# A change to a kernel

A Trainium2 kernel in Tile. Each change is traced through the code before it is run; then its result is given, and at the end why.

## The inputs

From the reference program:

~~~python
D_MODEL = 2048
BATCH = 1
SEQ = 256
DEPTH = 1
N_BRANCH = 4
BRANCH_W = 512
ML_HEADS = 4
ML_DQK = 64
ML_DV = 128
ML_CHUNK = 128
ML_CONV = 3
ATT_WINDOW = (128, 512, 2048)
ATT_DIL = (1, 4, 16)
ATT_NGROUP = 3
ATT_HEADS = 8
ATT_DH = 64
ATT_W = ATT_NGROUP * ATT_HEADS * ATT_DH
SG_CHUNK = 128
SG_GROUPS = 4
SG_DG = BRANCH_W // SG_GROUPS
POOL_WINDOWS = (2, 4, 8, 16)
POOL_DG = BRANCH_W // len(POOL_WINDOWS)
N_EGROUPS = 4
EXP_PER_GROUP = 8
N_EXPERTS = N_EGROUPS * EXP_PER_GROUP
TOP_K = 2
D_EXPERT = 512
MOE_BLOCK = 128
ALPHA = (2.0 * DEPTH) ** 0.25
BETA = (8.0 * DEPTH) ** -0.25
LN_EPS = 1e-5
NEG = -1e30
IN_SIZES = (ML_HEADS * ML_DQK, ML_HEADS * ML_DQK, ML_HEADS * ML_DV, ML_HEADS * ML_DV, 2 * 2 * ML_HEADS,
            ATT_W, ATT_W, ATT_W, BRANCH_W, BRANCH_W, BRANCH_W)
D_IN = sum(IN_SIZES)
IN_SPLITS = tuple(int(c) for c in np.cumsum(IN_SIZES)[:-1])
kernel_name = "hybrid_bidir_mlstm_dilattn_sgmlp_pool_hmoe"
_first_inputs = setup_inputs
~~~

The reference program's inputs, by name, type and shape:

~~~text
x: float32 [1, 256, 2048]
w_in: float32 [1, 2048, 7696]
ml_conv_w: float32 [1, 3, 512]
ml_gate_b: float32 [1, 2, 2, 4]
ml_norm_w: float32 [1, 512]
sg_ln_g: float32 [1, 512]
sg_ln_b: float32 [1, 512]
sg_w: float32 [1, 4, 128, 128]
sg_b: float32 [1, 4, 128]
pool_w: float32 [1, 4, 128, 128]
pool_scale: float32 [1, 512]
w_gate: float32 [1, 2048, 8192]
b_gate: float32 [1, 8192]
w_branch: float32 [1, 4, 512, 2048]
w_out: float32 [1, 2048, 2048]
ln1_g: float32 [1, 2048]
ln1_b: float32 [1, 2048]
w_router_group: float32 [1, 2048, 4]
b_router_group: float32 [1, 4]
w_router_expert: float32 [1, 2048, 32]
b_router_expert: float32 [1, 32]
w_exp_gate: float32 [1, 32, 2048, 512]
w_exp_up: float32 [1, 32, 2048, 512]
w_exp_down: float32 [1, 32, 512, 2048]
ln2_g: float32 [1, 2048]
ln2_b: float32 [1, 2048]
~~~

## The kernel

This version passes the check below. Parts that the changes do not touch are left out, as marked.

~~~python
from contextlib import ExitStack
from itertools import count
import concourse.bass as bass
import concourse.tile as tile
from concourse import mybir
from concourse.bass import ds
from concourse.masks import make_identity
from concourse._compat import with_exitstack
F32 = mybir.dt.float32
F32R = mybir.dt.float32r
I32 = mybir.dt.int32
BF = mybir.dt.bfloat16
AF = mybir.ActivationFunctionType
OP = mybir.AluOpType
AX = mybir.AxisListType.X
PSUM = bass.MemoryType.PSUM
P = 128
T = 256
D = 2048
KT = D // P
NB = 4
NE = 32
CAP = 64
DE = 512
ALPHA = 2.0 ** 0.25
EPS = 1e-5
NEG = -1e30
MQ, MV, MO, AQ, AK, AV, SU, SV, PP = 0, 512, 1024, 1552, 3088, 4624, 6160, 6672, 7184
KC = 2
RAWN, SPLN = 6, 3
IN_ORDER = [MQ, MV, MO, SU, SV, PP] + [c + 512 * g for c in (AV, AK, AQ) for g in range(3)]
MIXERS = 0, 2, 3, 1
RINGS, LATE, RESIDUAL = (5, 8, 3, 1, 1), 8, 3
TURN = (0, 5), (1, 8), (2, 1), (3, 1), (2, 2), (4, 1)
LAST = (0, 512), (512, 512), (1024, 512), (1536, 256), (1792, 256)
EARLY = 25, 40, 3
AHEAD = (0, 6, 12), (0, 6, 12), (0, 8), ()
WARM, START = 5, 40
@with_exitstack
def kernel_body(ctx: ExitStack, tc: tile.TileContext, a, out):
    nc = tc.nc
    V, S, G, PE = nc.vector, nc.scalar, nc.gpsimd, nc.tensor
    def pool(name, bufs=1, **kw):
        return ctx.enter_context(tc.tile_pool(name=name, bufs=bufs, **kw))
    loads_in_order = ExitStack()
    loads_in_order.enter_context(tc.manual_schedule(engines={mybir.EngineType.SP}))
# ... lines 47 to 50 left out
    splp = dense.enter_context(tc.tile_pool(name="splp", bufs=SPLN))
    rawp = dense.enter_context(tc.tile_pool(name="rawp", bufs=RAWN))
    bigm = dense.enter_context(tc.tile_pool(name="bigm", bufs=1))
    big = bigx.enter_context(tc.tile_pool(name="big", bufs=1))
    pacc = pool("pacc", 2, space=PSUM)
    psm = pool("psm", 4, space=PSUM)
    def big_tile(tag, dt, name):
        return big.tile([P, 4096], dt, tag=tag, name=name)
    def mid_tile(tag, dt, name):
        return bigm.tile([P, 12 * T if tag[-1] == "a" else 4 * T + 8], dt, tag=tag, name=name)
    def sm(name):
        return psm.tile([P, 512], F32, tag="sm", name=name)
    def acc2(name):
        return pacc.tile([P, 1024], F32, tag="acc", name=name)
    bg = []
    def tick():
        while bg:
            try:
                next(bg[0])
                return
            except StopIteration:
                bg.pop(0)
    def drain():
        while bg:
            tick()
    zeros = splp.tile([P, P], mybir.dt.bfloat16, tag="lo", name="zeros")
# ... lines 77 to 81 left out
    xl = big_tile("b2", F32R, "xl").rearrange("p (k t) -> p k t", k=KT)
    def split(hi, lo, src):
        S.activation(hi, src, AF.Copy)
        V.tensor_tensor(lo, src, hi.bitcast(F32), op=OP.subtract)
    def load_x(k0, n):
        r = rawp.tile([P, n, T], F32, tag="raw", name="xraw")
        nc.sync.dma_start(r, a["xT"].rearrange("(p k) t -> p k t", p=P)[:, k0:k0 + n])
        split(xh[:, k0:k0 + n], xl[:, k0:k0 + n], r)
    def load_split(view, k0, c0, xload=False):
        w = 512
        r = rawp.tile([P, KC, w], F32, tag="raw", name="wraw")
        h = splp.tile([P, KC, w], F32R, tag="hi", name="whi")
        l = splp.tile([P, KC, w], F32R, tag="lo", name="wlo")
# ... lines 95 to 100 left out
        if xload and k0 == KT - 2 * KC:
            started.append(G.tensor_copy(glob.tile([1, 1], F32, name="mark"), r[0:1, 0, 0:1]).ins)
# ... lines 103 to 121 left out
    def side_load(dst, src):
        with tc.issue_after(started[0]):
            nc.gpsimd.dma_start(dst, src)
    def next_block():
        while len(ready) < SPLN - 1:
            spec = next(blocks, None)
            if spec is None:
                break
            ready.append(load_split(*spec))
        return ready.pop(0)
# ... lines 132 to 174 left out
    ident = glob.tile([P, P], F32, name="ident")
    epsc = glob.tile([P, 1], F32, name="epsc")
    cols = glob.tile([P, 116], F32, name="cols")
# ... lines 178 to 181 left out
    wr = glob.tile([P, KT, 36], F32, name="wr")
    wrs = glob.tile([P, 2, 36], F32, name="wrs")
    g1k = glob.tile([P, KT], F32, name="g1k")
    b1k = glob.tile([P, KT], F32, name="b1k")
    rbias = glob.tile([1, 36], F32, name="rbias")
    def constants():
# ... lines 188 to 190 left out
        rows = rawp.tile([116, P], F32, tag="raw", name="rows")
# ... lines 192 to 198 left out
        pt = sm("pt_cols")
        PE.transpose(pt[:, :116], rows, ident[:116, :116])
        V.tensor_copy(cols, pt[:, :116])
    def router_constants():
# ... lines 203 to 210 left out
        ones = rawp.tile([P, P], F32, tag="raw", name="ones")
        G.memset(ones, 1.0)
        wtmp = rawp.tile([P, KT, 36], F32, tag="raw", name="wtmp")
# ... lines 214 to 219 left out
        pt = sm("pt_rs")
# ... lines 221 to 226 left out
    vap = pool_x.enter_context(tc.tile_pool(name="vap", bufs=1, side="right"))
    va = vap.tile([P, 3, 2, 512], F32, name="va")
    mixx = ExitStack()
    mix = mixx.enter_context(tc.tile_pool(name="mix", bufs=1, side="right"))
# ... lines 231 to 238 left out
    def conv_silu():
        for m in range(4):
            V.tensor_scalar(qk[:, m], qkp[:, m, 0:256], convw[:, m:m + 1], None, op0=OP.mult)
            for j in (1, 2):
                V.scalar_tensor_tensor(qk[:, m], qkp[:, m, j:j + 256], convw[:, 4 * j + m:4 * j + m + 1], qk[:, m],
                                       op0=OP.mult, op1=OP.add)
            yield
        S.activation(m5[:, 1032:2056], m5[:, 1032:2056], AF.Silu)
        V.tensor_scalar(m5[:, 1032:1544], m5[:, 1032:1544], 0.125, None, op0=OP.mult)
    NR = 64
    rt_ = lambda n: mix.tile([NR, T], F32, tag=n, name=n)
    gs = mix.tile([16, T], F32, name="gs")
    wgr = mix.tile([P, KT, 16], F32, name="wgr")
    wgs = mix.tile([P, KT, 48], F32R, name="wgs")
# ... lines 253 to 259 left out
        pg = sm("ps_gates")
# ... lines 261 to 267 left out
    acol = mix.tile([P, 2, NR], F32, name="acol")
    fcol = mix.tile([P, 2, NR], F32, name="fcol")
    def mlstm():
        zi, zf = rt_("zi"), rt_("zf")
        gb = mix.tile([NR, 2], F32, name="gb")
# ... lines 273 to 284 left out
        S.activation(e, e, AF.Exp, scale=-1.0)
        V.tensor_scalar(w, e, 1.0, None, op0=OP.add)
        yield
        S.activation(y, w, AF.Ln)
        V.tensor_scalar(w, w, 1.0, None, op0=OP.subtract)
        V.tensor_scalar(den, w, 0.0, None, op0=OP.is_equal)
        V.tensor_tensor(w, w, den, op=OP.add)
        yield
        V.tensor_tensor(y, y, den, op=OP.add)
        V.reciprocal(w, w)
        V.tensor_tensor(y, y, w, op=OP.mult)
        V.tensor_tensor(y, y, e, op=OP.mult)
        yield
        lf = den
        V.scalar_tensor_tensor(lf, zf, 0.0, y, op0=OP.min, op1=OP.subtract)
# ... lines 300 to 304 left out
        on = rt_("e")
        G.memset(on, 1.0)
        bc = rt_("w")
        V.tensor_tensor_scan(bc, on, fl2, 0.0, op0=OP.mult, op1=OP.add)
        aa = zi2
        V.tensor_tensor(aa, zi2, bc, op=OP.subtract)
        yield
        mm = rt_("y")
        V.tensor_tensor_scan(mm, aa, aa, 0.0, op0=OP.max, op1=OP.max)
        flr = rt_("fl2")
        V.tensor_tensor(flr, bc, mm, op=OP.add)
        S.activation(flr, flr, AF.Exp, scale=-1.0)
# ... lines 317 to 322 left out
        nm2 = mix.tile([P, T], F32R, name="nm2")
        twohot = mix.tile([P, NR], F32R, name="twohot")
# ... lines 325 to 333 left out
        stat = mix.tile([P, 8, 6], F32, name="stat")
        mv = mix.tile([P, 8, 2], F32, name="mv")
        sT, pT = {}, {}
        def weights(h, d):
            if d == 0:
# ... lines 339 to 343 left out
                sT[h] = mix.tile([P, 2, T], F32, tag="sT", name="sT", bufs=2)
# ... lines 345 to 348 left out
            for s in range(2):
                lo, hi = (s * P, T) if d == 0 else (0, (s + 1) * P)
                e1 = mix.tile([P, T], F32, tag="e1", name="e1", bufs=4)
# ... lines 352 to 359 left out
        def values(h, d):
# ... lines 361 to 368 left out
            for t in range(2):
                o = psn[:, t * 129:(t + 1) * 129]
                dn = mix.tile([P, 1], F32, tag="dn", name="dn", bufs=4)
# ... lines 372 to 389 left out
        rstd = mix.tile([P, 8], F32, name="rstd")
# ... lines 391 to 397 left out
        for h in range(4):
# ... lines 399 to 402 left out
            yt = mix.tile([P, T], F32, tag="yt", name="yt", bufs=2)
            V.scalar_tensor_tensor(yt, pt[:, :T], mlnw[:, h:h + 1], so[:, h], op0=OP.mult, op1=OP.mult)
            split(yh[:, 0, h], yl[:, 0, h], yt)
    sgw = mix.tile([P, 4, P], F32, name="sgw")
    sgr = {n: mix.tile([P, 512], F32, name=n) for n in ("sg_ln_g", "sg_ln_b", "sg_b")}
    def sg_constants():
        side_load(sgw, a["sg_wT"])
        for n, dst in sgr.items():
            r = rawp.tile([1, 512], F32, tag="raw", name="sgrow")
            side_load(r, a[n].rearrange("(o c) -> o c", o=1))
            G.partition_broadcast(dst, r)
            yield
    def spatial_gating():
        sstat = mix.tile([P, 2, 6], F32, name="sstat")
        smv = mix.tile([P, 2, 2], F32, name="smv")
        srs = mix.tile([P, 2], F32, name="srs")
# ... lines 419 to 429 left out
        for g in range(4):
# ... lines 431 to 433 left out
            yt = mix.tile([P, T], F32, tag="yt", name="yt", bufs=2)
# ... lines 435 to 439 left out
    pw = mix.tile([P, 4, P], F32, name="pw")
    pp = mix.tile([P, 4, 272], F32, name="pp")
    def pooling():
        ti = mix.tile([P, T], F32, name="ti")
        with tc.issue_after(started[0]):
            G.iota(ti, pattern=[[1, T]], base=0, channel_multiplier=0, allow_small_or_imprecise_dtypes=True)
        for g in range(4):
            h = 1 << g
            cnt = mix.tile([P, T], F32, tag="cnt", name="cnt")
            ct = mix.tile([P, T], F32, tag="ct", name="ct")
# ... lines 450 to 455 left out
            while w < 2 * h:
                n -= w
                nx = mix.tile([P, 272], F32, tag="win", name="win", bufs=2)
# ... lines 459 to 461 left out
            dd = mix.tile([P, T], F32, tag="ct", name="dd")
# ... lines 463 to 467 left out
            yt = mix.tile([P, T], F32, tag="yt", name="yt", bufs=2)
# ... lines 469 to 497 left out
    def v_rows(g, vT):
        for s in range(2):
            pt = sm("pt_v")
            for m in range(4):
                PE.transpose(pt[:, m * P:(m + 1) * P], vT[:, m, s * P:(s + 1) * P], ident)
            S.activation(va[:, g, s], pt, AF.Copy)
            yield
    for g in range(3):
        ps = dense_T(KT, xh, xl)
        vT = rawp.tile([P, 4, T], F32, tag="raw", name="vT")
# ... lines 508 to 513 left out
    att = attx.enter_context(tc.tile_pool(name="att", bufs=1, side="right", reuse_waits="tile"))
    jrow = att.tile([P, T], F32, name="jrow")
    nd = att.tile([P, 2, 512], F32, name="nd")
    icol = att.tile([P, 2], F32, name="icol")
    def distances():
# ... lines 519 to 521 left out
        pt = sm("pt_j")
# ... lines 523 to 527 left out
        for s in range(2):
            dist = att.tile([P, T], F32, tag="yta", name="dist", bufs=2)
# ... lines 530 to 534 left out
            dint = att.tile([P, P], I32, tag="dint", name="dint", bufs=2)
            V.tensor_copy(dint, dist[:, s * P:(s + 1) * P])
            for g, msk in ((1, 3), (2, 15)):
                o = nd[:, s, T + P * (g - 1):T + P * g]
                dm = att.tile([P, P], I32, tag="dint", name="dm", bufs=2)
                V.tensor_scalar(dm, dint, msk, None, op0=OP.bitwise_and)
                dmf = att.tile([P, P], F32, tag="sc", name="dmf", bufs=2)
# ... lines 542 to 548 left out
    qa, ka = (bigm.tile([P, 12, T], F32, tag=tag, name=nm) for tag, nm in (("m5a", "qa"), ("m6a", "ka")))
    q2 = [bigm.tile([P, 3, T], F32R, tag=tag, name="q2") for tag in ("m5b", "m6b")]
    k2 = att.tile([P, 2, 3, 2, T], F32R, name="k2")
# ... lines 552 to 561 left out
    def attention():
        sc, pT = {}, {}
        def parts(hp):
            S.activation(q2[0], qa[:, hp:12:4], AF.Copy)
            G.tensor_tensor(q2[1], qa[:, hp:12:4], q2[0].bitcast(F32), op=OP.subtract)
            for j in range(2):
                pr = slice(64 * j, 64 * j + 64)
                S.activation(k2[pr, 0, :, j], ka[pr, hp:12:4], AF.Copy)
                G.tensor_tensor(k2[pr, 1, :, j], ka[pr, hp:12:4], k2[pr, 0, :, j].bitcast(F32), op=OP.subtract)
        def scores(hp, s):
# ... lines 572 to 581 left out
            for j in range(2):
                slope = 2.0 ** (-(2 * hp + j + 1) / 3.0)
                t = att.tile([P, 512], F32, tag="sc", name="sc", bufs=2)
# ... lines 585 to 588 left out
                st = att.tile([P, 4], F32, tag="st", name="st", bufs=4)
# ... lines 590 to 594 left out
        def turn(hp, s, j):
            if s == 0:
                pT[hp, j] = att.tile([P, 2, 512], F32, tag="pT", name="pT", bufs=3)
            ptp = sm("pt_p")
            for b in range(4):
                PE.transpose(ptp[:, b * P:(b + 1) * P], sc[hp, s, j][:, b * P:(b + 1) * P], ident)
            S.activation(pT[hp, j][:, s], ptp, AF.Copy)
        def outputs(hp):
            po = sm("ps_o")
            blocks = [(0, 0, None), (0, 1, None)] + [(g, s, s) for g in (1, 2) for s in range(2)]
            for i, (g, kt, s) in enumerate(blocks):
                b = kt if g == 0 else g + 1
                for j in range(2):
                    h = 2 * hp + j
                    pr = slice(64 * j, 64 * j + 64)
                    o = po[pr, :T].rearrange("p (s q) -> p s q", s=2) if s is None else po[pr, s * P:(s + 1) * P]
                    src = pT[hp, j][:, :, b * P:(b + 1) * P] if s is None else pT[hp, j][:, s, b * P:(b + 1) * P]
                    PE.matmul(o, va[:, g, kt, 64 * h:64 * h + 64], src, start=(i == 0), stop=(i >= 4),
                              skip_group_check=True)
            yt = att.tile([P, T], F32, tag="yta", name="yta", bufs=2)
# ... lines 615 to 618 left out
        yield
        for i in range(len(units) + 1):
            if i < len(units):
                scores(*units[i])
                yield
                if i % 2 and i < 7:
                    parts(units[i][0] + 1)
            if i:
# ... lines 627 to 629 left out
                if i % 2 == 0:
                    outputs(units[i - 1][0])
                    yield
    rings, x1p, xk_p, ys_p, xe_p, hs_p, ex_p = [], [], [], [], [], [], []
    w1v = a["w_exp_gate"].rearrange("e (p k) f -> e p (k f)", p=P)
    w3v = a["w_exp_up"].rearrange("e (p k) f -> e p (k f)", p=P)
    w2v = a["w_exp_down"].rearrange("e (p k) c -> e p k c", p=P)
    def expert_loads():
        for p in range(NE // 2):
            for wv in (w1v, w3v):
                for k0 in range(0, KT, 4):
                    for j in range(2):
                        yield wv[2 * p + j][:, k0 * DE:(k0 + 4) * DE]
            if p == NE // 2 - 1:
                for c, w in LAST:
                    for j in range(2):
                        yield w2v[2 * p + j][:, :, c:c + w]
# ... lines 647 to 653 left out
    def places():
        turn = [i for i in TURN for i in [i[0]] * i[1]]
        index = (i for i in count() if i not in (15, 19, 20))
        slot = lambda i: rings[i].tile([P, 2048], F32, tag="er", name="er")
        for i in turn:
            n = next(index)
            if n == 16:
                yield 15, ys_p[0].tile([P, 2048], F32, tag="ys", name="er_ys")
            yield n, slot(i)
        for s in range(2):
            yield 19 + s, x1p[0].tile([P, D], F32, tag=f"x1{s}", name="er_x1")
        while True:
            for i in turn:
                yield next(index), slot(i)
    place = places()
    def prefetch():
        i, t = next(place)
        src = loads[i]
        nc.sync.dma_start(t if len(src.shape) == 2 else t[:, :src.shape[1] * src.shape[2]].rearrange("p (k c) -> p k c", k=src.shape[1]), src)
        loaded[i] = t
    def eload():
        while used[0] not in loaded:
            prefetch()
        used[0] += 1
        return loaded.pop(used[0] - 1)
    def early():
        for i in range(EARLY[1]):
            if i >= EARLY[0] and (i - EARLY[0]) % EARLY[2] == 0:
                prefetch()
            yield
    def quarters(t):
        return [t[:, q * 4 * T:(q + 1) * 4 * T].rearrange("p (k t) -> p k t", k=4) for q in range(t.shape[1] // (4 * T))]
    bg.append(attention())
    gat = att
    for db in range(4):
        mer = gat.tile([P, 4 * T], F32, tag="mer", name="mer")
        for i, n in enumerate(MIXERS):
            ps = dense_T(KT, xh, xl)
            sig = gat.tile([P, 4 * T], F32, tag="sig", name="sig")
            for m in range(4):
                e = n * 16 + db * 4 + m
                S.activation(sig[:, m * T:(m + 1) * T], ps[:, m * T:(m + 1) * T], AF.Sigmoid, bias=bgate[:, e:e + 1])
            if db == 0 and n == 1:
                drain()
            ps = dense_T(4, yh[:, n], yl[:, n])
            if i == 0:
                V.tensor_tensor(mer, sig, ps, op=OP.mult)
            else:
                V.tensor_tensor(sig, sig, ps, op=OP.mult)
                V.tensor_tensor(mer, mer, sig, op=OP.add)
# ... lines 704 to 707 left out
        if db == 0:
            attx.close()
            pool_x.close()
            rings.append(pool("ring_e", RINGS[0], side="right", reuse_waits="tile"))
            gatx = ExitStack()
            gat = gatx.enter_context(tc.tile_pool(name="gat", bufs=1, side="right", reuse_waits="tile"))
        if db == 2:
            bg.append(early())
    drain()
    gatx.close()
    bigx.close()
    x1p.append(pool("x1p", side="right", reuse_waits="tile"))
    rings.append(pool("ring_a", RINGS[1], side="right", reuse_waits="tile"))
    x1 = [x1p[0].tile([P, D], F32, tag=f"x1{s}", name="x1") for s in range(2)]
    def bcast_row(dst, src, row):
        nc.gpsimd.dma_start(row, src.rearrange("(o c) -> o c", o=1))
        G.partition_broadcast(dst, row)
    stat = glob.tile([P, 2, 5, 6], F32, name="lstat")
    def ln_stats(s):
        mv = glob.tile([P, 2], F32, tag="lmv", name="lmv", bufs=2)
        rs = glob.tile([P, 2], F32, tag="lrs", name="lrs", bufs=2)
        V.bn_aggr(mv, stat[:, s, 0:4])
        S.activation(rs[:, 0:1], mv[:, 1:2], AF.Sqrt, bias=epsc)
        V.reciprocal(rs[:, 0:1], rs[:, 0:1])
        V.scalar_tensor_tensor(rs[:, 1:2], mv[:, 0:1], -1.0, rs[:, 0:1], op0=OP.mult, op1=OP.mult)
        return mv, rs
    wrp = ExitStack()
    wrt = wrp.enter_context(tc.tile_pool(name="wrt", bufs=1))
    wr2 = wrt.tile([P, 12, 72], F32R, name="wr2")
    split(wr2[:, :, 0:36], wr2[:, :, 36:72], wr[:, 0:12])
    stack = glob.tile([72, 36], F32, name="stack")
    V.tensor_tensor(stack, ident[0:72, 0:36], ident[0:72, 36:72], op=OP.add)
    pl, pl2 = sm("ps_lg"), sm("ps_lg2")
    last = [None]
    def router_products(c):
        yield
        for j in range(0, 4, 2):
            pt = sm("pt_x1")
            for i in range(2):
                for s in range(2):
                    k = 4 * c + j + i
                    PE.transpose(pt[:, i * T + s * P:i * T + (s + 1) * P], x1[s][:, k * P:(k + 1) * P], ident)
            xt = rawp.tile([P, 2, 2, T], F32R, tag="raw", name="x1T")
            split(xt[:, 0], xt[:, 1], pt.rearrange("p (k t) -> p k t", k=2))
# ... lines 752 to 757 left out
        if c == 2:
            S.activation(glob.tile([P, 1], F32, tag="warm", name="warm"), stat[:, 0, 2, 1:2], AF.Sqrt, bias=epsc, scale=0.0)
            lgt = rawp.tile([72, T], F32, tag="raw", name="lgt")
            S.activation(lgt, pl2[0:72, :T], AF.Copy)
            yield
            for s in range(2):
                PE.matmul(pl[:, 36 * s:36 * s + 36], lgt[:, s * P:(s + 1) * P], stack, start=(s == 0), stop=False,
                          skip_group_check=True)
    def last_router_products(s):
        pt = sm("pt_x1")
        for i in range(4):
            PE.transpose(pt[:, i * P:(i + 1) * P], x1[s][:, (12 + i) * P:(13 + i) * P], ident)
        xt = splp.tile([P, 512], F32, tag="lo", name="x1T")
        S.activation(xt, pt, AF.Copy)
        for i in range(4):
            last[0] = PE.matmul(pl[:, 36 * s:36 * s + 36], xt[:, i * P:(i + 1) * P], wr[:, 12 + i],
                                start=False, stop=(i == 3), skip_group_check=True)
    for c in range(4):
        cc = slice(512 * c, 512 * (c + 1))
        for s in range(2):
            nc.gpsimd.dma_start(x1[s][:, cc], a["x"][s * P:(s + 1) * P, cc])
        ps = dense_N(KT, mh, ml, lambda k0: prefetch() if k0 in AHEAD[c] else None, halves=c == 3)
        for s in range(2):
            V.scalar_tensor_tensor(x1[s][:, cc], x1[s][:, cc], ALPHA, ps[s] if c == 3 else ps[:, 512 * s:512 * (s + 1)],
                                   op0=OP.mult, op1=OP.add)
            V.bn_stats(stat[:, s, c], x1[s][:, cc])
            if c == 3:
                last_router_products(s)
        if c < 3:
            bg.append(router_products(c))
    wrp.close()
    mvs, rss = zip(*(ln_stats(s) for s in range(2)))
    dense.close()
    xk_p.append(pool("xkp", reuse_waits="tile"))
    ys_p.append(pool("ysp", reuse_waits="tile"))
    rings.append(pool("ring_b", RINGS[2], reuse_waits="tile"))
    xe_p.append(pool("xep", reuse_waits="tile"))
    hs_p.append(pool("hsp", reuse_waits="tile"))
    for i, n in enumerate(RINGS[3:]):
        rings.append(pool(f"ring_c{i}", n, reuse_waits="tile"))
    rt = pool("rt", 1, reuse_waits="tile")
    ex_p.append(pool("ex", 1, reuse_waits="tile"))
    iv = rt.tile([P, NE], F32, name="iv")
    i64 = rt.tile([P, CAP], F32, name="i64")
    onesb = rt.tile([P, P], BF, name="onesb")
    upper = rt.tile([P, P], BF, name="upper")
    G.iota(iv, pattern=[[1, NE]], base=-64, channel_multiplier=0, allow_small_or_imprecise_dtypes=True)
    G.iota(i64, pattern=[[1, CAP]], base=1, channel_multiplier=0, allow_small_or_imprecise_dtypes=True)
    G.memset(onesb, 1.0)
    G.affine_select(upper, onesb, pattern=[[1, P]], compare_op=OP.is_gt, fill=0.0, base=0, channel_multiplier=-1)
    lg = rt.tile([P, 2, 36], F32, name="lg")
    for s in range(2):
        V.scalar_tensor_tensor(lg[:, s], pl[:, s * 36:(s + 1) * 36], rss[s][:, 0:1], wrs[:, 1], op0=OP.mult, op1=OP.add)
    xk = xk_p[0].tile([P, 2, KT, P], F32, name="xk")
    for k in range(0, KT, 4):
        for s in range(2):
            S.activation(xk[:, s, k:k + 4], x1[s].rearrange("p (q k) -> p k q", k=KT)[:, k:k + 4], AF.Identity,
                         bias=rss[s][:, 1:2], scale=rss[s][:, 0:1])
    r1 = lambda n: rt.tile([P, 2, 1], F32, name=n)
    def first_max(src, n, nm):
        mx, ix = r1("mx" + nm), r1("ix" + nm)
        eq = rt.tile([P, 2, n], F32, name="eq" + nm)
        V.tensor_reduce(mx, src, axis=AX, op=OP.max)
        for s in range(2):
            V.scalar_tensor_tensor(eq[:, s], src[:, s], mx[:, s], iv[:, :n], op0=OP.is_equal, op1=OP.mult)
        V.tensor_reduce(ix, eq, axis=AX, op=OP.min)
        return mx, ix
    products_in_order = ExitStack()
    products_in_order.enter_context(tc.manual_schedule(engines={mybir.EngineType.PE}))
    wrf = wr.rearrange("p k c -> p (k c)")
    junk = sm("junk")
    for i in range(WARM):
        PE.matmul(junk, wrf[:, 0:P], wrf[:, 0:512], start=True, stop=True)
    def keep_clock(t):
        PE.matmul(junk[0:2 * NE], t.rearrange("p s e -> p (s e)"), wrf[:, 0:512], start=True, stop=True)
    gmx, gix = first_max(lg[:, :, 0:4], 4, "g")
    gneg = rt.tile([P, 2, 4], F32, name="gneg")
    for s in range(2):
        V.tensor_scalar(gneg[:, s], iv[:, :4], gix[:, s], NEG, op0=OP.not_equal, op1=OP.mult)
    le = rt.tile([P, 2, NE], F32, name="le")
    V.tensor_tensor(le.rearrange("p s (g e) -> p s g e", g=4), lg[:, :, 4:36].rearrange("p s (g e) -> p s g e", g=4),
                    gneg[:, :, :, None].to_broadcast([P, 2, 4, 8]), op=OP.add)
    keep_clock(le)
    mx1, ix1 = first_max(le, NE, "a")
    oh1 = rt.tile([P, 2, NE], F32, name="oh1")
    V.tensor_tensor(oh1, iv[:, None, :].to_broadcast([P, 2, NE]), ix1.to_broadcast([P, 2, NE]), op=OP.is_equal)
    keep_clock(oh1)
    le2 = rt.tile([P, 2, NE], F32, name="le2")
    V.scalar_tensor_tensor(le2, oh1, 4.0 * NEG, le, op0=OP.mult, op1=OP.add)
    keep_clock(le2)
    mx2, ix2 = first_max(le2, NE, "b")
    asg = rt.tile([P, 2, NE], BF, name="asg")
    for s in range(2):
# ... lines 851 to 855 left out
    pos = rt.tile([P, 2, NE], F32, name="pos")
    V.scalar_tensor_tensor(pos.rearrange("p s e -> p (s e)"), pp_[:, 0:64], 1.0, asg.rearrange("p s e -> p (s e)"),
                           op0=OP.add, op1=OP.mult)
    wts = rt.tile([P, 2, NE], F32, name="wts")
    cnt = rt.tile([1, NE + 1], I32, name="cnt")
    def route_weights():
        pe4 = rt.tile([P, 2, 4], F32, name="pe4")
        V.tensor_tensor(pe4, lg[:, :, 0:4], gmx.to_broadcast([P, 2, 4]), op=OP.subtract)
        S.activation(pe4, pe4, AF.Exp)
        psel = r1("psel")
        V.tensor_reduce(psel, pe4, axis=AX, op=OP.add)
        V.reciprocal(psel, psel)
        ex, w1s, w2s = r1("ex"), r1("w1s"), r1("w2s")
        V.tensor_tensor(ex, mx2, mx1, op=OP.subtract)
        S.activation(ex, ex, AF.Exp)
        V.tensor_scalar(w1s, ex, 1.0, None, op0=OP.add)
        V.reciprocal(w1s, w1s)
        V.tensor_tensor(w2s, ex, w1s, op=OP.mult)
        V.tensor_tensor(w1s, w1s, psel, op=OP.mult)
        V.tensor_tensor(w2s, w2s, psel, op=OP.mult)
# ... lines 876 to 879 left out
        for s in range(2):
            PE.matmul(pc[:, 0:NE], onesb, asg[:, s], start=(s == 0), stop=(s == 1))
        V.tensor_copy(cnt[:, 0:NE], pc[0:1, 0:NE])
        V.tensor_reduce(cnt[:, NE:NE + 1], pc[0:1, 0:NE], axis=AX, op=OP.max)
    lnrow = wrf[0:16, 0:512]
    for j, k in enumerate(("ln1_g", "ln1_b", "ln2_g", "ln2_b")):
        nc.gpsimd.dma_start(lnrow[4 * j:4 * j + 4], a[k].rearrange("(m c) -> m c", c=512))
    def ln_row(r):
        pg = sm("ps_ln")
        PE.matmul(pg, ident[:16, r:r + 1].to_broadcast([16, P]), lnrow, start=True, stop=True)
        return pg
    gb2 = [], []
    b2 = a["ln2_b"].rearrange("(o c) -> o c", o=1)
    def ln2_scale():
        while len(loads) - 1 not in loaded:
            prefetch()
        for b in gb2:
            b.append(next(place)[1])
        nc.sync.dma_start(gb2[1][0], b2.to_broadcast([P, D]))
        for c in range(4):
            S.activation(gb2[0][0][:, 512 * c:512 * (c + 1)], ln_row(8 + c), AF.Copy)
            yield
    def residual():
        for c in range(4):
            cc = slice(512 * c, 512 * (c + 1))
            pg = ln_row(c)
            for s in range(2):
                pr = sm("ps_r")
                V.scalar_tensor_tensor(pr.rearrange("p (q k) -> p q k", k=KT),
                                       xk[:, s, :, 32 * c:32 * (c + 1)].rearrange("p k q -> p q k"), ALPHA,
                                       pg.rearrange("p (q k) -> p q k", k=KT), op0=OP.mult, op1=OP.mult)
                V.tensor_tensor(acc[s][:, cc], acc[s][:, cc], pr, op=OP.add)
            yield
            pg = ln_row(4 + c)
            for s in range(2):
                V.scalar_tensor_tensor(acc[s][:, cc], pg, ALPHA, acc[s][:, cc], op0=OP.mult, op1=OP.add)
            yield
    def affine(i, o, src, k):
        if i % 2:
            return S.activation(o, src, AF.Identity, bias=b1k[:, k:k + 1], scale=g1k[:, k:k + 1])
        return V.tensor_scalar(o, src, g1k[:, k:k + 1], b1k[:, k:k + 1], op0=OP.mult, op1=OP.add)
    def late_block(e, b):
        pcol = ex_p[0].tile([P, 2, 2], F32, tag="pcol", name="pcol")
        V.tensor_scalar(pcol[:, 0, :, None], pos[:, :, ds(e, 1)], float(b * CAP), None, op0=OP.subtract)
        V.tensor_copy(pcol[:, 1, :, None], wts[:, :, ds(e, 1)])
        oh = ex_p[0].tile([P, 2, CAP], F32, tag="oh", name="oh_l", bufs=2)
        ow = ex_p[0].tile([P, 2, CAP], F32, tag="ow", name="ow_l")
        for s in range(2):
            V.tensor_scalar(oh[:, s], i64, pcol[:, 0, s:s + 1], None, op0=OP.is_equal)
            V.tensor_scalar(ow[:, s], oh[:, s], pcol[:, 1, s:s + 1], None, op0=OP.mult)
        xe = rings[2].tile([P, KT, CAP], F32, tag="er", name="xe_l")
        for k in range(0, KT, 8):
            pd = sm("ps_dl")
            for j in range(8):
                for s in range(2):
                    PE.matmul(pd[:, j * CAP:(j + 1) * CAP], xk[:, s, k + j], oh[:, s], start=(s == 0), stop=(s == 1))
            for j in range(8):
                affine(k // 8, xe[:, k + j], pd[:, j * CAP:(j + 1) * CAP], k + j)
        gu = acc2("gu_l")
        for wv, o0 in ((w1v, 0), (w3v, 512)):
            for k0 in range(0, KT, 2):
                wt = rings[2].tile([P, 1024], F32, tag="er", name="er_l")
                nc.sync.dma_start(wt, wv[ds(e, 1), :, k0 * DE:(k0 + 2) * DE].rearrange("e p f -> (e p) f"))
                for k in range(2):
                    PE.matmul(gu[:CAP, o0:o0 + 512], xe[:, k0 + k], wt[:, k * DE:(k + 1) * DE],
                              start=(k0 + k == 0), stop=(k0 + k == KT - 1))
        hst = hs_p[0].tile([P, 2, DE], F32, tag="hs", name="hs_l")
        hs = hst[:, 0]
        S.activation(hs[:CAP], gu[:CAP, 0:512], AF.Silu)
        V.tensor_tensor(hs[:CAP], hs[:CAP], gu[:CAP, 512:1024], op=OP.mult)
        hsk = hs[:CAP].rearrange("p (f k) -> p k f", k=4)
        pt = sm("pt_l")
        for k in range(4):
            PE.transpose(pt[:, k * CAP:(k + 1) * CAP], hsk[:, k], ident[:CAP, :CAP])
        hT = hst[:, 1, :4 * CAP].rearrange("p (k c) -> p k c", k=4)
        V.tensor_copy(hT.rearrange("p k c -> p (k c)"), pt[:, :4 * CAP])
        pt = sm("pt_l2")
        for s in range(2):
            PE.transpose(pt[:CAP, s * P:(s + 1) * P], ow[:, s], ident)
        cb = ex_p[0].tile([P, 2 * P], F32, tag="cb", name="cb_l")
        V.tensor_copy(cb[:CAP], pt[:CAP, :2 * P])
        for hf in range(2):
            py = acc2("py_l")
            for k in range(4):
                wt = rings[2].tile([P, 1024], F32, tag="er", name="er_l")
                nc.sync.dma_start(wt, w2v[ds(e, 1), :, k, hf * 1024:(hf + 1) * 1024].rearrange("e p c -> (e p) c"))
                for c in range(2):
                    PE.matmul(py[:CAP, c * 512:(c + 1) * 512], hT[:, k], wt[:, c * 512:(c + 1) * 512],
                              start=(k == 0), stop=(k == 3))
            ys = rings[2].tile([P, 1024], F32, tag="er", name="ys_l")
            V.tensor_copy(ys[:CAP], py[:CAP])
            for s in range(2):
                for c in range(2):
                    pc = sm("ps_cl")
                    PE.matmul(pc, cb[:CAP, s * P:(s + 1) * P], ys[:CAP, c * 512:(c + 1) * 512], start=True, stop=True)
                    o = acc[s][:, hf * 1024 + c * 512:hf * 1024 + (c + 1) * 512]
                    V.tensor_tensor(o, o, pc, op=OP.add)
    def dispatch(p):
        oh = ex_p[0].tile([P, 2, 2, CAP], F32, tag="oh", name="oh", bufs=2)
        eg = slice(2 * p, 2 * p + 2)
        V.tensor_tensor(oh, i64[:, None, None, :].to_broadcast([P, 2, 2, CAP]),
                        pos[:, :, eg, None].to_broadcast([P, 2, 2, CAP]), op=OP.is_equal)
        xe = xe_p[0].tile([P, KT, 2, CAP], F32, tag="xe", name="xe")
        return xe, oh
    def dispatch_part(p, k):
        xe, oh = keep[p]
        pd = sm("ps_d")
        for j in range(4):
            for s in range(2):
                PE.matmul(pd[:, j * P:(j + 1) * P], xk[:, s, k + j], oh[:, s].rearrange("p e c -> p (e c)"),
                          start=(s == 0), stop=(s == 1))
        for j in range(4):
            affine(k // 4, xe[:, k + j].rearrange("p e c -> p (e c)"), pd[:, j * P:(j + 1) * P], k + j)
    def gate_up(p, beside):
        gu = acc2("gu")
        for i, o0 in enumerate((0, 512)):
            for k0 in range(0, KT, 2):
                for f in beside.get(8 * i + k0 // 2, ()):
                    f()
                xe = keep[p][0]
                if k0 % 4 == 0:
                    wt = [eload() for j in range(2)]
                for k in range(k0, k0 + 2):
                    for j in range(2):
                        PE.matmul(gu[64 * j:64 * j + 64, o0:o0 + 512], xe[:, k, j],
                                  wt[j][:, k % 4 * DE:(k % 4 + 1) * DE], start=(k == 0), stop=(k == KT - 1))
        hst = hs_p[0].tile([P, 2, DE], F32, tag="hs", name="hs")
        hs = hst[:, 0]
        S.activation(hs, gu[:, 0:512], AF.Silu)
        V.tensor_tensor(hs, hs, gu[:, 512:1024], op=OP.mult)
        return hst
    def turn_hidden(hst):
        hT = hst[:, 1].rearrange("p (k c) -> p k c", k=4)
        hsk = hst[:, 0].rearrange("p (f k) -> p k f", k=4)
        pt = sm("pt_hs")
        for k in range(4):
            PE.transpose(pt[:, k * P:(k + 1) * P], hsk[:, k], ident)
        S.activation(hT.rearrange("p k c -> p (k c)"), pt, AF.Copy)
        return hT
    def turn_places(p):
        oh = keep[p][1]
        pt = sm("pt_oh")
        ohf = [oh[:, s].rearrange("p e c -> p (e c)") for s in range(2)]
        for s in range(2):
            PE.transpose(pt[:, s * P:(s + 1) * P], ohf[s], ident)
        for s in range(2):
            PE.matmul(pt[:, 2 * P:2 * P + 2], ohf[s], wts[:, s, 2 * p:2 * p + 2], start=(s == 0), stop=(s == 1),
                      skip_group_check=True)
        cb = ex_p[0].tile([P, 2 * P], F32R, tag="cb", name="cb")
        V.tensor_copy(cb, pt[:, :2 * P])
        ws = ex_p[0].tile([P, 1], F32, tag="ws", name="ws", bufs=2)
        for j in range(2):
            V.tensor_copy(ws[64 * j:64 * j + 64], pt[64 * j:64 * j + 64, 2 * P + j:2 * P + j + 1])
        return cb, ws
    def weighed(src, ws, t):
        yh, yl = t[:, 0, 0:src.shape[1]], t[:, 1, 0:src.shape[1]]
        S.activation(yh, src, AF.Copy, scale=ws)
        V.scalar_tensor_tensor(yl, src, ws, yh.bitcast(F32), op0=OP.mult, op1=OP.subtract)
        return yh, yl
    def combine(c, ys, cb, w=512, first=False, last=False):
        pcs = []
        for s in range(2):
            pcs.append(sm("ps_c")[:, 0:w])
            for i in range(2):
                PE.matmul(pcs[s], cb[:, s * P:(s + 1) * P], ys[i], start=(i == 0), stop=(i == 1))
        for s in range(2):
            o = acc[s][:, c:c + w]
            if first:
                V.tensor_copy(o, pcs[s])
            else:
                V.tensor_tensor(o, o, pcs[s], op=OP.add)
            if last:
                V.bn_stats(stat[:, s, LAST.index((c, w))], o)
    def down(hT):
        py = [acc2("py") for hf in range(2)]
        for k in range(4):
            wt = [eload() for j in range(2)]
            for c in range(4):
                for j in range(2):
                    PE.matmul(py[c // 2][64 * j:64 * j + 64, c % 2 * 512:(c % 2 + 1) * 512], hT[:, k, 64 * j:64 * j + 64],
                              wt[j][:, c * 512:(c + 1) * 512], start=(k == 0), stop=(k == 3))
        return [py[c // 2][:, c % 2 * 512:(c % 2 + 1) * 512] for c in range(4)]
    def down_last(hT, cb, ws):
        before = None
        for i, (c, w) in enumerate(LAST):
            py = acc2("py")
            wt = [eload() for j in range(2)]
# ... lines 1067 to 1070 left out
            if before is not None:
                combine(*before, last=True)
            before = c, weighed(py[:, 0:w], ws, ys[:, i % 2]), cb, w
        combine(*before, last=True)
    NP = NE // 2
    keep = {}
    keep[0] = dispatch(0)
    pending = []
    def finish():
        combine(*pending.pop(0))
    acc = ys = None
    for p in range(NP):
        if p == LATE:
            most = nc.values_load(cnt[0:1, NE:NE + 1], min_val=0, max_val=T)
        last = p == NP - 1
        beside = {1: [finish], 2: [finish]} if p else {i: [lambda k=k: dispatch_part(0, k) for k in ks]
                                                       for i, ks in ((0, (0, 4)), (2, (8,)), (4, (12,)))}
        if p == 0:
            beside[6] = [route_weights]
        if p == RESIDUAL:
            res = residual()
            beside |= {i: [lambda: next(res)] for i in range(4, 12)}
        if last:
            scale2 = ln2_scale()
            beside |= {i: [lambda: next(scale2)] for i in (10, 12, 14, 15)}
        hst = gate_up(p, beside)
        if last:
            S.activation(glob.tile([P, 1], F32, tag="warm", name="warm2"), hst[:, 0, 0:1], AF.Sqrt, bias=epsc, scale=0.0)
            hT = turn_hidden(hst)
            cb, ws = turn_places(p)
            down_last(hT, cb, ws)
            break
        keep[p + 1] = dispatch(p + 1)
        dispatch_part(p + 1, 0)
        dispatch_part(p + 1, 4)
        hT = turn_hidden(hst)
        cb, ws = turn_places(p)
        dispatch_part(p + 1, 8)
        py = down(hT)
        if p == 0:
            ys = ys_p[0].tile([P, 2, 2, 512], F32R, tag="ys", name="ys")
            acc = [x1p[0].tile([P, D], F32, tag=f"x1{s}", name="acc") for s in range(2)]
        dispatch_part(p + 1, 12)
        for c in range(2):
            combine(512 * c, weighed(py[c], ws, ys[:, c]), cb, first=(p == 0))
        pending += [(512 * c, weighed(py[c], ws, ys[:, c - 2]), cb, 512, p == 0) for c in (2, 3)]
    products_in_order.close()
    lmv = ex_p[0].tile([P, 2, 2], F32, name="lmv")
    lrs = ex_p[0].tile([P, 2], F32, name="lrs")
    lnb = ex_p[0].tile([P, 2], F32, name="lnb")
    def ln2_stats():
        for s in range(2):
            V.bn_aggr(lmv[:, s], stat[:, s])
        S.activation(lrs, lmv[:, :, 1], AF.Sqrt, bias=epsc)
        V.reciprocal(lrs, lrs)
        V.scalar_tensor_tensor(lnb, lmv[:, :, 0], -1.0, lrs, op0=OP.mult, op1=OP.mult)
    ln2_stats()
    loads_in_order.close()
    with tc.If(most > CAP):
        with tc.For_i(0, NE) as e:
            n = nc.values_load(cnt[0:1, ds(e, 1)], min_val=0, max_val=T)
            for b in range(1, T // CAP):
                with tc.If(n > b * CAP):
                    late_block(e, b)
        for s in range(2):
            for i, (c, w) in enumerate(LAST):
                V.bn_stats(stat[:, s, i], acc[s][:, c:c + w])
        ln2_stats()
    ctx.enter_context(tc.manual_schedule(engines={mybir.EngineType.DVE, mybir.EngineType.Pool, mybir.EngineType.SP}))
    for i, pooled in ((0, 0), (1, 1), (2, 0), (5, 1), (3, 0), (4, 0), (7, 0), (6, 0)):
        s, c = divmod(i, 4)
        cc = slice(512 * c, 512 * (c + 1))
        g2, bb2 = (t[0][:, cc] for t in gb2)
        o = acc[s][:, cc]
        if pooled:
            S.activation(o, o, AF.Identity, bias=lnb[:, s:s + 1], scale=lrs[:, s:s + 1])
            G.tensor_tensor(o, o, g2, op=OP.mult)
            G.tensor_tensor(o, o, bb2, op=OP.add)
        else:
            V.scalar_tensor_tensor(o, o, lmv[:, s, 0:1], g2, op0=OP.subtract, op1=OP.mult)
            V.scalar_tensor_tensor(o, o, lrs[:, s:s + 1], bb2, op0=OP.mult, op1=OP.add)
        nc.sync.dma_start(out[s * P:(s + 1) * P, cc], o)
_SAME = ["w_in", "ml_conv_w", "ml_gate_b", "ml_norm_w", "sg_ln_g", "sg_ln_b", "sg_b", "pool_w", "pool_scale", "w_gate",
         "b_gate", "w_branch", "w_out", "ln1_g", "ln1_b", "w_router_group", "b_router_group", "w_router_expert",
         "b_router_expert", "w_exp_gate", "w_exp_up", "w_exp_down", "ln2_g", "ln2_b"]
def _layout(inputs):
    import numpy as _np
    arr = {n: _np.asarray(inputs[n])[0] for n in _SAME}
    arr["sg_b"] = arr["sg_b"].reshape(-1)
    x = _np.asarray(inputs["x"])[0]
    arr["x"] = x
    arr["xT"] = x.T
    arr["sg_wT"] = _np.asarray(inputs["sg_w"])[0].transpose(2, 0, 1)
    return {n: _np.ascontiguousarray(v) for n, v in arr.items()}
def kernel(**inputs):
    import numpy as _np
    import concourse.bacc as _bacc
    import concourse.tile as _tile
    from concourse import mybir as _mybir
    from concourse.bass_utils import run_bass_kernel_spmd as _run
    nc = _bacc.Bacc("TRN2", target_bir_lowering=False, num_devices=1)
    arrays, args = {}, {}
    for name, v in _layout(inputs).items():
        arrays[f"in_{name}_dram"] = v
        args[name] = nc.dram_tensor(f"in_{name}_dram", v.shape, _mybir.dt.from_np(v.dtype), kind="ExternalInput").ap()
    out = nc.dram_tensor("out_0_dram", (T, D), F32, kind="ExternalOutput").ap()
    with _tile.TileContext(nc, schedule_with_timeline_sim=True) as tc:
        kernel_body(tc, args, out)
    r = _run(nc, [arrays], core_ids=[0])
    return r.results[0]["out_0_dram"].reshape(1, T, D)
~~~

## The check

Each version is built for the chip and then run in the instruction-level simulator with its race detector on. The run must end, and the outputs must be finite and agree with the reference within bounds. A version can fail by a data race, a semaphore race, a deadlock, NaN or inf, wrong values, a read of memory that it has not written, or a refusal by the build. The simulator fills memory that was never written with NaN and refuses most reads of bytes that still belong to an earlier tile. Tile gives a tile its slot at its first write; tiles of one tag take their slots in the order in which the code first writes them, while other ready work may be reordered; a deadlock over slots is found when the kernel is built.

## Change 1, to the kernel above

~~~diff
--- before.py
+++ after.py
@@ -888,17 +888,22 @@
         pg = sm("ps_ln")
         PE.matmul(pg, ident[:16, r:r + 1].to_broadcast([16, P]), lnrow, start=True, stop=True)
         return pg
-    gb2 = [], []
-    b2 = a["ln2_b"].rearrange("(o c) -> o c", o=1)
     def ln2_scale():
         while len(loads) - 1 not in loaded:
             prefetch()
-        for b in gb2:
-            b.append(next(place)[1])
-        nc.sync.dma_start(gb2[1][0], b2.to_broadcast([P, D]))
+        raw, hi, g2 = (next(place)[1] for i in range(3))
+        rows2.extend([hi[0:6, :].bitcast(F32R), g2])
+        for i in range(6):
+            nc.gpsimd.dma_start(raw[i:i + 1], a["ln2_b" if i % 2 else "ln2_g"].rearrange("(o c) -> o c", o=1))
+        sel = ex_p[0].tile([8, 1], F32, name="sel")
+        V.scalar_tensor_tensor(sel, ident[0:8, 2:3], -1.0, ident[0:8, 3:4], op0=OP.mult, op1=OP.subtract)
         for c in range(4):
-            S.activation(gb2[0][0][:, 512 * c:512 * (c + 1)], ln_row(8 + c), AF.Copy)
-            yield
+            cc = slice(512 * c, 512 * (c + 1))
+            S.activation(g2[:, cc], ln_row(8 + c), AF.Copy)
+            S.activation(rows2[0][:, cc], raw[0:6, cc], AF.Copy)
+            V.scalar_tensor_tensor(rows2[0][:, cc], hi[0:6, cc], sel[0:6], raw[0:6, cc], op0=OP.mult, op1=OP.add)
+            yield
+    rows2 = []
     def residual():
         for c in range(4):
             cc = slice(512 * c, 512 * (c + 1))
@@ -1036,6 +1041,10 @@
         S.activation(yh, src, AF.Copy, scale=ws)
         V.scalar_tensor_tensor(yl, src, ws, yh.bitcast(F32), op0=OP.mult, op1=OP.subtract)
         return yh, yl
+    def scale_last(c, w):
+        for s in range(2):
+            o = acc[s][:, c:c + w]
+            V.tensor_tensor(o, o, rows2[1][:, c:c + w], op=OP.mult)
     def combine(c, ys, cb, w=512, first=False, last=False):
         pcs = []
         for s in range(2):
@@ -1050,6 +1059,8 @@
                 V.tensor_tensor(o, o, pcs[s], op=OP.add)
             if last:
                 V.bn_stats(stat[:, s, LAST.index((c, w))], o)
+        if last and (c, w) != LAST[-1]:
+            scale_last(c, w)
     def down(hT):
         py = [acc2("py") for hf in range(2)]
         for k in range(4):
@@ -1078,12 +1089,27 @@
     pending = []
     def finish():
         combine(*pending.pop(0))
+    def late_places():
+        while pending:
+            finish()
+        products_in_order.close()
+        loads_in_order.close()
+        with tc.If(most > CAP):
+            with tc.For_i(0, NE) as e:
+                n = nc.values_load(cnt[0:1, ds(e, 1)], min_val=0, max_val=T)
+                for b in range(1, T // CAP):
+                    with tc.If(n > b * CAP):
+                        late_block(e, b)
+        loads_in_order.enter_context(tc.manual_schedule(engines={mybir.EngineType.SP}))
+        products_in_order.enter_context(tc.manual_schedule(engines={mybir.EngineType.PE}))
     acc = ys = None
     for p in range(NP):
         if p == LATE:
             most = nc.values_load(cnt[0:1, NE:NE + 1], min_val=0, max_val=T)
         last = p == NP - 1
-        beside = {1: [finish], 2: [finish]} if p else {i: [lambda k=k: dispatch_part(0, k) for k in ks]
+        if p == LATE + 2:
+            late_places()
+        beside = {i: [finish] for i in range(1, 1 + len(pending))} if p else {i: [lambda k=k: dispatch_part(0, k) for k in ks]
                                                        for i, ks in ((0, (0, 4)), (2, (8,)), (4, (12,)))}
         if p == 0:
             beside[6] = [route_weights]
@@ -1115,40 +1141,34 @@
             combine(512 * c, weighed(py[c], ws, ys[:, c]), cb, first=(p == 0))
         pending += [(512 * c, weighed(py[c], ws, ys[:, c - 2]), cb, 512, p == 0) for c in (2, 3)]
     products_in_order.close()
+    loads_in_order.close()
     lmv = ex_p[0].tile([P, 2, 2], F32, name="lmv")
     lrs = ex_p[0].tile([P, 2], F32, name="lrs")
     lnb = ex_p[0].tile([P, 2], F32, name="lnb")
-    def ln2_stats():
-        for s in range(2):
-            V.bn_aggr(lmv[:, s], stat[:, s])
-        S.activation(lrs, lmv[:, :, 1], AF.Sqrt, bias=epsc)
-        V.reciprocal(lrs, lrs)
-        V.scalar_tensor_tensor(lnb, lmv[:, :, 0], -1.0, lrs, op0=OP.mult, op1=OP.mult)
-    ln2_stats()
-    loads_in_order.close()
-    with tc.If(most > CAP):
-        with tc.For_i(0, NE) as e:
-            n = nc.values_load(cnt[0:1, ds(e, 1)], min_val=0, max_val=T)
-            for b in range(1, T // CAP):
-                with tc.If(n > b * CAP):
-                    late_block(e, b)
-        for s in range(2):
-            for i, (c, w) in enumerate(LAST):
-                V.bn_stats(stat[:, s, i], acc[s][:, c:c + w])
-        ln2_stats()
-    ctx.enter_context(tc.manual_schedule(engines={mybir.EngineType.DVE, mybir.EngineType.Pool, mybir.EngineType.SP}))
-    for i, pooled in ((0, 0), (1, 1), (2, 0), (5, 1), (3, 0), (4, 0), (7, 0), (6, 0)):
+    col = ex_p[0].tile([P, 2, 6], F32R, name="col")
+    G.memset(col.bitcast(F32), 1.0)
+    G.memset(col[:, :, 5].bitcast(F32), 0.0)
+    for s in range(2):
+        V.bn_aggr(lmv[:, s], stat[:, s])
+    S.activation(lrs, lmv[:, :, 1], AF.Sqrt, bias=epsc)
+    scale_last(*LAST[-1])
+    V.reciprocal(lrs, lrs)
+    V.scalar_tensor_tensor(lnb, lmv[:, :, 0], -1.0, lrs, op0=OP.mult, op1=OP.mult)
+    V.tensor_copy(col[:, :, 0:3:2], lnb[:, :, None].to_broadcast([P, 2, 2]))
+    V.tensor_tensor(col[:, :, 4], lnb, col[:, :, 0].bitcast(F32), op=OP.subtract)
+    pt = sm("pt_col")
+    for s in range(2):
+        PE.transpose(pt[:6, s * P:(s + 1) * P], col[:, s].bitcast(F32), ident)
+    lhs = hs_p[0].tile([P, 2 * P], F32R, tag="hs", name="lhs")
+    V.tensor_copy(lhs[:6], pt[:6, 0:2 * P])
+    ctx.enter_context(tc.manual_schedule(engines={mybir.EngineType.DVE, mybir.EngineType.SP}))
+    for i in range(8):
         s, c = divmod(i, 4)
         cc = slice(512 * c, 512 * (c + 1))
-        g2, bb2 = (t[0][:, cc] for t in gb2)
+        pg = sm("ps_b")
+        PE.matmul(pg, lhs[:6, s * P:(s + 1) * P], rows2[0][:, cc], start=True, stop=True)
         o = acc[s][:, cc]
-        if pooled:
-            S.activation(o, o, AF.Identity, bias=lnb[:, s:s + 1], scale=lrs[:, s:s + 1])
-            G.tensor_tensor(o, o, g2, op=OP.mult)
-            G.tensor_tensor(o, o, bb2, op=OP.add)
-        else:
-            V.scalar_tensor_tensor(o, o, lmv[:, s, 0:1], g2, op0=OP.subtract, op1=OP.mult)
-            V.scalar_tensor_tensor(o, o, lrs[:, s:s + 1], bb2, op0=OP.mult, op1=OP.add)
+        V.scalar_tensor_tensor(o, o, lrs[:, s:s + 1], pg, op0=OP.mult, op1=OP.add)
         nc.sync.dma_start(out[s * P:(s + 1) * P, cc], o)
 _SAME = ["w_in", "ml_conv_w", "ml_gate_b", "ml_norm_w", "sg_ln_g", "sg_ln_b", "sg_b", "pool_w", "pool_scale", "w_gate",
          "b_gate", "w_branch", "w_out", "ln1_g", "ln1_b", "w_router_group", "b_router_group", "w_router_expert",
~~~

### Trace

1. Hunks in order.
- `ln2_scale`: `gb2`'s two places become three (`raw`, `hi`, `g2`). Adds six gpsimd loads, `sel` [8,1] in the `ex` pool, and `rows2`. The SP load of `b2` goes.
- `scale_last`: in-place multiply of `acc` by `g2`.
- `combine`: calls it when `last`, except for `LAST[-1]`.
- `late_places`: moves the overflow loop to before pair 10. It touches tags `er` (ring 2), `oh`, `ow`, `pcol`, `cb`, `hs`, `acc`, `sm`.
- `beside`: one `finish` per pending item.
- Tail: `col` [P,2,6], transposes to `pt_col`, `lhs` in tag `hs`, eight K=6 matmuls to `ps_b`, one vector instruction per chunk.

2. Which slots do the three places take? Pairs 0 to 14 use 16+8=24 loads each, and the last uses 16+10=26, so there are 386 loads, 0..385. `turn` has 5+8+1+1+2+1=18 entries. The cycle starts at index 21, so 385 = 21+18*20+4 falls on the fifth entry of ring 0. Indices 386, 387 and 388 are entries 5, 6 and 7, all in ring 1 (8 slots). Their predecessors are 368, 369 and 370.

3. What has been read by then? The last pair starts at load 360. The first `next(scale2)` runs at position 10, before that position's `eload`. Positions 0, 2, 4, 6 and 8 took ten loads, 360..369. The old two places needed 368 and 369, both already read. The third needs 370, whose matmuls are written later. Is that a cycle?

4. First writes in code order are `raw` (DMA), `g2` (activation), then `hi` (through `rows2[0]`). So `hi` is the one that waits for 370. Its first write is `S.activation(rows2[0][:, cc], raw[0:6, cc], AF.Copy)`. The PE, kept in order, has `ln_row(8)`'s matmul and then position 10's products. `ln_row(8)` needs an `sm` slot, freed by the `g2` activation, which does not depend on `hi`. Position 10's products need `xe`, `gu` and loads 370 and 371. On SP, loads 370..385 take over slots of 352..367, all read. Nothing before the release of 370 waits for `hi`. ScalarE and VectorE are not under manual order here, so the blocked copy can be placed after those products. Positions 12, 14 and 15 need `ps_ln` slots only. No cycle follows, though the slack of the old pair of places is gone.

5. Values in `rows2[0]`. `raw` rows 0..5 are g, b, g, b, g, b. `sel` is `-ident[:,2] - ident[:,3]`: -1 at rows 2 and 3, otherwise 0. The copy writes the rounded value. Then `hi*sel + raw` gives raw-hi in rows 2 and 3 and the rounded raw elsewhere. In-place input and output coincide exactly, and both SBUF inputs start at partition 0. The rows are g_hi, b_hi, g_lo, b_lo, g_hi, b_hi.

6. Values in `col`: ones everywhere, zero in column 5, `lnb` rounded in 0 and 2 (`0:3:2`), remainder in 4. The product is lnb_hi*g_hi + b_hi + lnb_hi*g_lo + b_lo + lnb_lo*g_hi + 0, which is lnb*g+b to split precision. With `lnb` = -mean*rstd, `o*lrs + pg` equals ((acc-mean)*rstd)*g+b provided `o` holds acc*g. Algebra agrees.

7. Is every column scaled exactly once, after its statistics? `LAST` covers 0..2047. `combine(..., last=True)` does add, `bn_stats`, then `scale_last` for the first four. The fifth, (1792,256), is scaled by `scale_last(*LAST[-1])` after the tail's `bn_aggr`. Pair 14's pending chunks finish at positions 1 and 2 of pair 15, before any scaling. The printed calls give once each; a middle part of `down_last` is left out. `rows2` is filled at position 10, before `down_last` reads `rows2[1]`.

8. Overflow at p=10: is `acc` complete enough? It was initialised in pair 0 (chunks 0 and 1 directly, 2 and 3 through pending in pair 1). The residual went in at pair 3. Late contributions only add, and `bn_stats` comes at pair 15, so removing the recomputation inside the `If` loses nothing. `most` is loaded at p=8, before its use, `cnt` and `wts` date from pair 0, and `pos` from before it.

9. Live tiles across that block. `pending` is emptied first, so `cb` (one slot) is free. `hs` of pair 9 has been transposed and read. Both `acc` PSUM slots were read by `weighed`. `keep[10]` holds `xe` in its own pool, which `late_block` does not use. It also holds one of two `oh` slots, read later by `turn_places(10)`. Do the three `oh_l` tiles then run into it? They could only if slots were taken round-robin. Slots come from a free pool: `xe_l` sits in ring 2's three slots while sixteen `er_l` tiles pass through the other two, impossible under rotation. So one free `oh` slot serves the three in turn.

10. Ring 2 at that point: on-demand `eload` has consumed loads up to 239, so no traced load is unread. `xe_l`, `er_l` and `ys_l` find three releasable slots. Loads for pair 10 are written after the block.

11. Contexts: products close, loads close, the block runs, then loads and products enter again; both stacks are reusable. At the end they close in the same order. `beside` for p=10 is `{}` because pending is empty; in the other pairs after pair 0 `finish` stands at positions 1 and 2. `finish` is never called on an empty list.

12. Tail operands. `PE.transpose(pt[:6, ...], col[:, s].bitcast(F32), ident)` takes [128,6] to [6,128] in one bank, at disjoint columns, with no accumulation. `lhs[:6]` is copied as F32R and `rows2[0]` last written through an F32R view; both start at partition 0 with K=6. Output is 512 fp32, one bank. VectorE reads one PSUM input. GpSimd touches only SBUF `col`. `lhs` (1024 B) fits the 4096 B `hs` slot, whose last holder is finished.

13. Space. Visible large pools: 40+16+64+16+8+24+8+4+8+8 = 196 KiB = 200704 B. Visible `glob` with 32 B rounding is about 4512 B, `rt` about 3680 B, `ex` 2048+512+32+1024+64+96 = 3776 B. Sum 212672 B against 208 KiB = 212992 B, which the Trainium skill's SBUF page gives as the approximate usable size. New: `sel` 32 B and `col` 64 B, giving 212768 B, 224 B under. Tiles in left-out lines could eat this margin, and the exact limit is approximate too, so it stays a real but unproved risk.

14. Ordering of removed waits: the SP load of `b2` and the pooled GpSimd tail vanish along with their readers. The new gpsimd loads into `raw` are tracked tile writes ahead of the ScalarE copy. Final `ps_b` tiles are written in code order and VectorE consumes them in that order, four slots cycling.

15. Weighing. No fault is established by the printed lines. The riskiest new access is the first write of `hi`, needing load 370's slot before that load's products are written; it closes because nothing before the release of 370 waits for `hi`. Remaining risks are a slot deadlock there and the few hundred bytes of SBUF. The forecast is a pass.

Verdict before the run: it passes the check (chance of passing: 71 in 100).

### Result

The version deadlocked.

~~~text
DeadlockException: Deadlock detected!
Tile oh_l_13353 (needed by I-13322, BassTileConditionalBlock from kernel.py::1097) is waiting for a slot of tag 'oh' of pool 'ex' (bufs=2); only 1 of that tag's slots is held (by oh_13159), but this control-flow block can't start until as many are free as its body uses.
If the tiles on a line above must be live at the same time, raise bufs= for their tag or give some of them another tag.
  line 1197, in kernel: with _tile.TileContext(nc, schedule_with_timeline_sim=True) as tc:
~~~

## Trying a fix

The message says that the conditional block cannot start until as many slots of tag `oh` are free as its body uses; the tag has `bufs=2`, and `oh_13159` holds one. `dispatch(10)`, written in pair 9, fills `keep[10]`, and `turn_places(10)` reads that tile only after the block. `if p == LATE + 2:` with `late_places()` puts the block between them. Its three `oh_l` tiles count for both slots, so the block and the reader wait for each other. The old block came after every reader. The repair tried here keeps `oh_l` off that tag without more space. The one slot of `cb` serves: `pending` is emptied first, 512 B fit in 1024 B, and `oh_l` is last read before `cb_l` is written. Raising `bufs` would cost 1024 B for each slot added.

~~~diff
--- before.py
+++ after.py
@@ -928,5 +928,5 @@
         V.tensor_scalar(pcol[:, 0, :, None], pos[:, :, ds(e, 1)], float(b * CAP), None, op0=OP.subtract)
         V.tensor_copy(pcol[:, 1, :, None], wts[:, :, ds(e, 1)])
-        oh = ex_p[0].tile([P, 2, CAP], F32, tag="oh", name="oh_l", bufs=2)
+        oh = ex_p[0].tile([P, 2, CAP], F32, tag="cb", name="oh_l")
         ow = ex_p[0].tile([P, 2, CAP], F32, tag="ow", name="ow_l")
         for s in range(2):
~~~

The block no longer asks for `oh`, so `keep[10]` can stay live across it. Its other tags, `hs`, `cb`, `pcol`, `ow`, `acc`, `sm` and `er` of ring 2, have no tile that is read after the block. Within a body `oh_l` ends before `cb_l` begins, so one slot suffices, and no byte is added. What remains is what the deadlock may have hidden: the late slot of `hi`, the narrow space total and the new tail. A pass is likelier than not. Chance of passing: 77 in 100.

The patched version passed the check.

The pass confirms that freeing the block of tag `oh` ends the deadlock and that `hi`'s late slot and the space total also build; the patched version was not run on a chip. The patch cures the fault and keeps the moved block. The next `oh_l` must follow the last read of the previous `cb_l`, but VectorE writes it after its own `V.tensor_tensor(o, o, pc, op=OP.add)`, which already waits for the matmul that makes that read. Tag `hs`, whose tile is first written after `oh_l`'s last read, looks like another place.

## Why change 1 failed

The deciding rule comes from the message: a control-flow block starts only when, for each tag, as many slots are free as its body uses for tiles first written in it; here the `oh` tile of `keep[10]`, whose last reader is written after the block, keeps its slot throughout.

In the passing kernel the same `late_block` stood after the pair loop. The last pair breaks before another `dispatch`, so no `oh` was held there.

On a chip. The build stops while the instructions are being ordered, so no program exists and nothing reaches a chip.

The trace in hindsight. Step 9 failed. It found the right place, that `keep[10]` "also holds one of two `oh` slots, read later by `turn_places(10)`", then closed it with "one free `oh` slot serves the three in turn".

That assumed slots of a control-flow block need only come free one by one, as in straight code. The argument from `xe_l` and the sixteen `er_l` tiles only shows that slots need not rotate. All three ring 2 slots are releasable at entry, so it says nothing of a block entered with a slot held.

Comparing each tag's use in the body with the slots free at entry would have shown it: `oh` comes up short, while `cb`, `hs`, `pcol`, `ow` and ring 2 hold nothing that is read after the block.

Step 15 ranked the first write of `hi` as the riskiest access. Of the two risks it carried, the slot for `hi` from step 4 and the byte margin from step 13 are both unchanged in the patched version, and neither stopped it.

To carry over. When a control-flow block is moved between a tile's first write and its last read, count for every tag the body uses how many slots are held at entry. Where, as with `oh` here, the block uses no tile of the tag written before it, it needs all the slots for the tiles first written in its body, up to the tag's `bufs`, to be free at once, not one in turn.
